# A change to a kernel

A Trainium2 kernel in Tile for eight cores. Each change is traced through the code before it is run; then its result is given, and at the end why.

## The inputs

From the reference program:

~~~python
D_MODEL = 1024
BATCH = 1
SEQ = 512
DEPTH = 1
GRID_W = 64
CTX_LEN = 256
N_FOURIER_GROUPS = 4
FOURIER_GROUP = 128
D_FOURIER = N_FOURIER_GROUPS * FOURIER_GROUP
D_RNN = D_MODEL
N_RNN_HEADS = 8
RNN_HEAD = D_RNN // N_RNN_HEADS
CONV_W = 4
CONV_LEFT = 2
LRU_C = 8.0
N_DIRS = 2
COL_F = D_FOURIER
COL_X = COL_F + D_RNN
COL_G = COL_X + D_RNN
COL_A = COL_G + D_MODEL
D_IN = COL_A + D_MODEL
N_EXPERTS = 16
CAPACITY_FACTOR = 2
D_EXPERT = 1536
N_MOD = 6
EPS = 1e-6
POS_MAX_PERIOD = 10000.0
kernel_name = 'hybrid_fourier_rglru_ec_moe_dit'
_drawn_inputs = setup_float32
def setup_float32(seed: int = 0) -> dict:
    key = jax.random.key(0)
    ks = jax.random.split(key, 24)
    f32 = jnp.float32
    def nrm(k, shape, fan_in):
        return jax.random.normal(k, shape, f32) * (fan_in ** -0.5)
    u = jax.random.uniform(ks[10], (DEPTH, N_DIRS, D_RNN), f32, 0.9, 0.999)
    s = u ** (1.0 / LRU_C)
    lru_lambda = jnp.log(s) - jnp.log1p(-s)
    return {
        'x': jax.random.normal(ks[0], (BATCH, SEQ, D_MODEL), f32),
        'c': jax.random.normal(ks[1], (BATCH, D_MODEL), f32),
        'ctx': jax.random.normal(ks[2], (BATCH, CTX_LEN, D_MODEL), f32),
        'c_ctx': jax.random.normal(ks[3], (D_MODEL,), f32),
        'w_ada': nrm(ks[4], (DEPTH, D_MODEL, N_MOD * D_MODEL), D_MODEL),
        'b_ada': 0.01 * jax.random.normal(ks[5], (DEPTH, N_MOD * D_MODEL), f32),
        'norm1_g': 1.0 + 0.02 * jax.random.normal(ks[6], (DEPTH, D_MODEL), f32),
        'norm2_g': 1.0 + 0.02 * jax.random.normal(ks[7], (DEPTH, D_MODEL), f32),
        'w_in': nrm(ks[8], (DEPTH, D_MODEL, D_IN), D_MODEL),
        'w_four': nrm(ks[9], (DEPTH, D_FOURIER, D_MODEL), D_FOURIER),
        'conv_w': nrm(ks[11], (DEPTH, CONV_W, D_RNN), CONV_W),
        'conv_b': 0.01 * jax.random.normal(ks[12], (DEPTH, D_RNN), f32),
        'lru_lambda': lru_lambda,
        'lru_wa': nrm(ks[13], (DEPTH, N_DIRS, N_RNN_HEADS, RNN_HEAD, RNN_HEAD), RNN_HEAD),
        'lru_ba': 0.01 * jax.random.normal(ks[14], (DEPTH, N_DIRS, D_RNN), f32),
        'lru_wi': nrm(ks[15], (DEPTH, N_DIRS, N_RNN_HEADS, RNN_HEAD, RNN_HEAD), RNN_HEAD),
        'lru_bi': 0.01 * jax.random.normal(ks[16], (DEPTH, N_DIRS, D_RNN), f32),
        'w_lru': nrm(ks[17], (DEPTH, D_RNN, D_MODEL), D_RNN),
        'w_out': nrm(ks[18], (DEPTH, D_MODEL, D_MODEL), D_MODEL),
        'w_router': nrm(ks[19], (DEPTH, D_MODEL, N_EXPERTS), D_MODEL),
        'w_gate_e': nrm(ks[20], (DEPTH, N_EXPERTS, D_MODEL, D_EXPERT), D_MODEL),
        'w_up_e': nrm(ks[21], (DEPTH, N_EXPERTS, D_MODEL, D_EXPERT), D_MODEL),
        'w_down_e': nrm(ks[22], (DEPTH, N_EXPERTS, D_EXPERT, D_MODEL), D_EXPERT),
        'final_g': 1.0 + 0.02 * jax.random.normal(ks[23], (D_MODEL,), f32),
    }
def setup_float32(seed=0):
    import zlib
    import numpy as np
    out = dict(_drawn_inputs(seed))
    spreads = {}
    factors = {'norm2_g': 5.38, 'conv_b': 3.648, 'lru_ba': 8.0, 'lru_bi': 8.0, 'final_g': 2.96}
    for name, (base, spread) in spreads.items():
        noise = np.random.default_rng([zlib.crc32(name.encode()), seed]).standard_normal(out[name].shape)
        drawn = base * np.exp(spread * noise) if base else spread * noise
        out[name] = __import__('jax').numpy.asarray(drawn.astype(out[name].dtype))
    for name, factor in factors.items():
        out[name] = (out[name] * factor).astype(out[name].dtype)
    return out
def setup_inputs():
    return {k: jnp.asarray(v).astype(jnp.bfloat16) for k, v in setup_float32(0).items()}
~~~

## The kernel

This version passes the check below. Parts that the changes do not touch are left out, as marked.

~~~python
import math
import numpy as np
import ml_dtypes
from concourse import mybir
import concourse.bass as bass
F32 = mybir.dt.float32
F32R = mybir.dt.float32r
BF = mybir.dt.bfloat16
F16 = mybir.dt.float16
ALU = mybir.AluOpType
AF = mybir.ActivationFunctionType
AX = mybir.AxisListType
G8 = [list(range(8))]
R8 = ("core_a", "core_b", "hbm")
DUMP = None
REC = None
WARM1 = 3
OFFS = {"crow": 256, "w_ada": 24576, "identb": 209728, "rows2": 121856, "x_sb": 61440, "pk16": 99328, "rows": 0, "ones": 209984, "epst": 211040,
    "onef": 208416, "wsrc": 198656, "ag1": 81920, "ag2": 202752, "fall": 77824, "qha": 36864, "qla": 45056, "ya": 53248, "la": 190464, "sqa": 210752,
    "x2a": 16384, "w_oc": 134144, "cs": 288, "ce": 320, "chl": 211104, "am1": 82944, "pkb": 139264, "gate": 211136, "wz_x": 181248, "ctx_sb": 93184,
    "lamc": 123968, "wai": 129024, "wz_f": 126976, "wz_g": 106496, "dtf": 186368, "wz_gf": 118784, "wz_gr": 97280, "wr8": 145408, "w_or": 179200,
    "w_four": 203776, "w_lru": 184320, "cols": 208928, "mhalf": 211072, "mod1": 83968, "AA": 123904, "wzr_x": 102400, "mask": 194560, "sq": 69632, "h": 0,
    "BB": 84096, "bhl": 210912, "zp0": 169984, "zp1": 205824, "idf": 207904, "cjunk": 81920, "cssq": 84160, "dgc": 120832, "wzr_f": 152576, "dg": 199680,
    "wzr_g": 114688, "war": 187904, "dft_c": 206880, "wzr_gf": 156672, "wzr_gr": 130048, "cst": 209440, "rsl": 192512, "hc": 81920, "spb": 172096, "spa":
    172064, "dft_t": 69632, "wg00": 160768, "wg01": 149504, "wg02": 90112, "wg03": 176128, "wg04": 173056, "wg05": 166912, "wg06": 163840, "wg07": 142336,
    "zb": 210976, "zt": 195584, "sA": 96256, "hba": 96384, "posrs": 210240, "poscs": 210496, "xs": 204800, "ztf": 84992, "ur": 102400, "wu00": 111616,
    "wu01": 108544, "wu02": 136192, "wu03": 120832, "wu04": 123904, "wu05": 93184, "fz": 88064, "thr0": 195584, "a0": 169984, "om0": 81920, "thr1":
    199680, "a1": 181248, "om1": 84992, "ztg": 67584, "ti0": 64512, "ti1": 61440, "am2": 96256, "h0": 195584, "gcs": 186368, "ge": 27648, "h1": 24576,
# ... lines 29 to 56 left out
def _hilo(a):
    hi = a.astype(ml_dtypes.bfloat16)
    lo = (a - hi.astype(np.float32)).astype(ml_dtypes.bfloat16)
    return hi, lo
def _tables():
    f = np.exp(-math.log(10000.0) * np.arange(256, dtype=np.float32) / 256).astype(np.float32)
    def emb(n):
        ang = (np.arange(n, dtype=np.float32)[:, None] * f).astype(np.float32)
        return np.concatenate([np.sin(ang), np.cos(ang)], -1).astype(np.float32)
# ... lines 66 to 69 left out
    selr = np.tile((np.arange(8)[:, None] == (t // 64)[None]), (2, 1)).astype(bf)
# ... lines 71 to 79 left out
    dft_c = np.tile(dft_c.astype(np.float16)[None], (2, 1, 1))
    tab["dft_t"] = np.concatenate([dft_t, dft_c], 2)
    return tab
def kernel(tc, ins, outs):
    nc = tc.nc
    V, S, P, T, D = nc.vector, nc.scalar, nc.gpsimd, nc.tensor, nc.sync
# ... lines 86 to 88 left out
    def dump(name, ap):
        if DUMP is not None:
            DUMP(nc, name, ap)
    with tc.sbuf_pool(name="pp", bufs=1) as pool, tc.psum_pool(name="ps", bufs=1) as psp, tc.manual_schedule():
        def sb(name, shape, dt=F32):
            if REC is not None:
                return REC(name, shape, dt, pool.tile(shape, dt, name=name, offset=0))
            return pool.tile(shape, dt, name=name, offset=OFFS[name])
        def ps(name, bank, shape=(128, 512), dt=F32):
            return psp.tile(list(shape), dt, name=name, offset=2048 * bank)
        def dma(eng, o, i):
            return eng.dma_start(out=o, in_=i)
        def bc(ap, shape):
            return ap.to_broadcast(shape)
        crow = sb("crow", [128, 2], BF)
        w_ada = sb("w_ada", [128, 6144], BF)
        S.dma_start(out=crow[:, 0:1], in_=ins["c"].rearrange("o (p a) -> (o p) a", a=1), allow_slow_non_contiguous=True)
        for i in range(2):
            dma(D, w_ada[:, 1024 * i:1024 * (i + 1)], ins["w_ada"][0][:, 1024 * i:1024 * (i + 1)])
        S.dma_start(out=crow[:, 1:2], in_=ins["c_ctx"].rearrange("(p a) -> p a", a=1), allow_slow_non_contiguous=True)
        S.preload_act_table_set("natural_log_exp_and_others")
        identb_t = sb("identb", [128, 128], BF)
        identb = lambda: identb_t[:]
        V.memset(identb_t[:], 0.0)
        P.affine_select(out=identb_t[:], in_=identb_t[:], compare_op=ALU.not_equal, fill=1.0, base=0, pattern=[[-1, 128]], channel_multiplier=1)
        rows = sb("rows", [64, 128], BF)
        rows2 = sb("rows2", [64, 128], BF)
        V.memset(rows2[:], 0.0)
        lamc = sb("lamc", [128, 2], BF)
        x_sb = sb("x_sb", [128, 4, 1024], BF)
        pk16 = sb("pk16", [16, 1536], BF)
# ... lines 120 to 137 left out
        V.memset(wsrc[:], 0.0)
        def warm(n, bank=7, cols=512):
            j = ps("warm", bank)
            for _ in range(n):
                T.matmul(j[:, 0:cols], ones[:], wsrc[:, 0:cols], start=True, stop=True)
        def gate_pe(ap, n, bank):
            j = ps("warm", bank)
            T.matmul(j[0:ap.shape[1], 0:4], ap, ap[:, 0:4], start=True, stop=True)
            warm(n, bank)
        AGP = "R p f -> S p R f"
        ag1 = sb("ag1", [128, 8, 32])
# ... lines 149 to 160 left out
        def send(dst, src, sem, pat=AGP, **kw):
            cc.remote_dma_broadcast_einops(dst, src, remote_sem=sem, repeat=pat, **kw)
        def recv(dst, sem):
            cc.wait_inc(sem, 16, acquire=[dst])
# ... lines 165 to 167 left out
        V.tensor_copy(cs[:], crow[:])
        V.tensor_scalar(ce[:], cs[:], -1.0, 80.0, ALU.mult, ALU.min)
        S.activation(ce[:], ce[:], AF.Exp)
        spa = sb("spa", [128, 2])
        spb = sb("spb", [128, 2])
        sA = sb("sA", [128, 2])
        hba = sb("hba", [128, 4])
# ... lines 175 to 181 left out
        for j in range(16):
            T.matmul(ap1[:, j], w_ada[:, 128 * j:128 * (j + 1)], chl[:].rearrange("p a b -> p (a b)"), start=True, stop=True)
        am1 = sb("am1", [128, 16, 2])
        V.tensor_reduce(am1[:].rearrange("p a b -> p (a b)"), ap1[:].rearrange("p j (n h) -> p (j n) h", h=2), AX.X, ALU.add)
        send(ag1[:], am1[:].rearrange("p a b -> p (a b)"), sm1)
        for h in range(2):
            hs = slice(64 * h, 64 * h + 64)
            V.tensor_copy(pkb[hs, 1024:1536].rearrange("p (a b) -> p a b", b=64), identb_t[hs, hs].rearrange("p (o b) -> p o b", o=1).to_broadcast([64, 8, 64]))
        gate = sb("gate", [128, 1])
        gate_i = P.memset(gate[:], 0.0)
        recv(ag1[:], sm1)
        w_in = ins["w_in"][0].rearrange("(k p) c -> p k c", p=128)
        wz = {}
        offs = {"x": pid * 128 + 512, "f": (pid // 2) * 128, "g": pid * 128 + 1536, "gf": pid * 128 + 2560, "gr": pid * 128 + 3584}
        def load_wz(nm):
            wz[nm] = sb("wz_" + nm, [128, 8, 128], BF)
            n = 4 if nm == "x" else 8
            return [dma(D, wz[nm][:, i:i + n], w_in[:, i:i + n, bass.ds(offs[nm], 128)]) for i in range(0, 8, n)][0]
        pkb_d()
        lx_i = load_wz("x")
        if True:
            tc.add_manual_dep(lx_i.ins, pkb_i.ins.name, mybir.DependencyInfo(mybir.DependencyClass.Sync, mybir.DependencyReason.DATA), reason="after the ada exchange")
# ... lines 204 to 211 left out
        V.memset(pkb[:, 0:512], 0.0)
        D.dma_start(out=lamc[:], in_=ins["lru_lambda"][0].rearrange("d p -> p d"), allow_slow_non_contiguous=True)
        wai = sb("wai", [128, 4, 128], BF)
        for d in range(2):
            dma(D, wai[:, 2 * d], ins["lru_wa"][0, d, 0])
            dma(D, wai[:, 2 * d + 1], ins["lru_wi"][0, d, 0])
        load_wz("f")
        load_wz("g")
        dtf = sb("dtf", [128, 3, 256], F16)
        dma(D, dtf[:].rearrange("p c t -> p (c t)"), tabs["dft_t"].rearrange("h p a -> h p a")[bass.ds(pid % 2, 1)].rearrange("h p a -> (h p) a"))
        dma(D, rows2[8:12, :], ins["conv_w"][0])
        dma(D, rows2[12:13, :], ins["conv_b"][:, :])
        dma(D, rows2[15:17, :], ins["lru_ba"][0])
        dma(D, rows2[17:19, :], ins["lru_bi"][0])
        dma(D, rows2[0:8, :], ins["final_g"].rearrange("(a b) -> a b", b=128))
        load_wz("gf")
        load_wz("gr")
        dma(D, w_ada[:, 2048:6144], ins["w_ada"][0][:, 2048:6144])
        posrs = sb("posrs", [16, 128], BF)
        poscs = sb("poscs", [128, 128], BF)
        wr = sb("wr", [128, 8, 16], BF)
        wr8 = sb("wr8", [8, 2048], BF)
        dma(D, wr8[:], ins["w_router"][0].rearrange("(k p) e -> k (p e)", p=128))
        w_or = sb("w_or", [128, 1024], BF)
        dma(D, w_or[:], ins["w_out"][0][bass.ds(pid * 128, 128), :])
        w_four = sb("w_four", [128, 4, 128], BF)
        dma(D, w_four[:], ins["w_four"][0].rearrange("(k p) e -> p k e", p=128))
        w_lru = sb("w_lru", [128, 8, 128], BF)
        dma(D, w_lru[:], ins["w_lru"][0].rearrange("(p k) e -> p k e", p=128))
        wts, wq = {}, []
        for e, nm in ((0, "g"), (0, "u"), (1, "g"), (0, "d"), (1, "u"), (1, "d")):
            for k in range((6, 4)[e] if nm == "d" else 8):
                wq.append((e, nm, k))
        wdma = []
        def wload(n, pace=4):
            for _ in range(min(n, len(wq))):
                e, nm, k = wq.pop(0)
                if nm == "d" and e == 1:
                    t = sb(f"w{nm}{e}{k}", [128, 12, 256], BF)
                    src = ins["w_down_e"][0, e].rearrange("(f p) d -> p f d", p=128)[:, :, 256 * k:256 * (k + 1)]
                    m, n = 12, 3
                elif nm == "d":
                    t = sb(f"w{nm}{e}{k}", [128, 2, 1024], BF)
                    src = ins["w_down_e"][0, e, 256 * k:256 * (k + 1), :].rearrange("(k p) d -> p k d", p=128)
                    m, n = 2, 2
                else:
                    t = sb(f"w{nm}{e}{k}", [128, 1536], BF)
                    src = ins["w_gate_e" if nm == "g" else "w_up_e"][0, e, 128 * k:128 * (k + 1), :]
                    m, n = 1536, 2
                for h in range(n):
                    sl_ = slice(h * m // n, (h + 1) * m // n)
                    i = dma(D, t[:, sl_], src[:, sl_])
                    if len(wdma) >= pace:
                        tc.add_manual_dep(i.ins, wdma[-pace].ins.name, mybir.DependencyInfo(mybir.DependencyClass.Sync, mybir.DependencyReason.DATA), reason="pace")
                    wdma.append(i)
                wts[e, nm, k] = t
        def xt(k, fill=(0, 0, 0)):
            p = ps(f"xt{k}", k % 4)
            pt, st = (pk16[:, 512:1024], pk16[:, 0:512]) if k < 4 else (pkb[:, 512:1024], pkb[:, 1024:1536])
            kk = k % 4
            T.matmul(p[:], pt[:, 128 * kk:128 * (kk + 1)], st, start=True, stop=False)
            for i in range(4):
                T.matmul(p[:, 128 * i:128 * (i + 1)], x_sb[:, i, 128 * k:128 * (k + 1)], identb(), start=False, stop=(i == 3))
                if i < 3:
                    warm(fill[i])
            return p
        def cxt(k2):
            p = ps(f"cxt{k2}", k2)
            for kk in range(2):
                for i in range(2):
                    for h in range(2):
                        T.matmul(p[:, 256 * kk + 128 * i:256 * kk + 128 * (i + 1)], ctx_sb[:, i, 128 * (2 * k2 + kk):128 * (2 * k2 + kk + 1)], dgc[:, i, h], start=(h == 0), stop=(h == 1))
            return p
        warm(3, cols=256)
        rt_ps = ps("rt_ps", 5, (128, 128))
        T.matmul(rt_ps[:, 0:64], rows[:], identb_t[0:64, 0:64], start=True, stop=True)
        xts = [xt(0, (2, 3, 1))]
        cols = sb("cols", [128, 128])
        V.tensor_copy(cols[:, 0:64], rt_ps[:, 0:64])
        xts += [xt(1)]
        xts += [xt(2), xt(3)]
        warm(2)
        cjunk = sb("cjunk", [128, 1024], BF)
        cssq = sb("cssq", [128, 2])
        dgc = sb("dgc", [128, 2, 2, 128], BF)
        mhalf = sb("mhalf", [128, 4])
        V.memset(mhalf[:], -0.5)
        V.memset(sqa[:, 8], 1024e-6)
        xs = sb("xs", [128, 4, 128], BF)
        mod1 = sb("mod1", [128, 16, 2])
        V.tensor_reduce(mod1[:].rearrange("p a b -> p (a b)"), ag1[:].rearrange("p r f -> p f r"), AX.X, ALU.add)
        AA = sb("AA", [128, 2, 8])
        BB = sb("BB", [128, 2, 8])
        for n in range(2):
            V.scalar_tensor_tensor(AA[:, n], mod1[:, 8:16, n], 1.0, cols[:, 8:16], ALU.add, ALU.add)
            V.tensor_tensor(AA[:, n], AA[:, n], cols[:, 48:56], ALU.mult)
        h = sb("h", [128, 8, 512], F32R)
        hc = sb("hc", [128, 8, 256], F32R)
        sq = sb("sq", [128, 8, 512], BF)
        ssq = ps("ssq", 4)
        zx = ps("zx", 6)
        zxc = ps("zxc", 7, (128, 256))
        rsl = sb("rsl", [128, 512])
        zp0 = sb("zp0", [128, 516], F32R)
        zp1 = sb("zp1", [128, 260], F32R)
        dg = sb("dg", [128, 4, 128], F32R)
        war = sb("war", [128, 4, 128], F32R)
        dft_c = sb("dft_c", [128, 256], F32R)
        dft_t = sb("dft_t", [128, 8, 256], F32R)
        wzr = {nm: sb("wzr_" + nm, [128, 8, 128], F32R) for nm in ("x", "f", "g", "gf", "gr")}
        def square(k):
            S.activation(sq[:, k], xts[k][:], AF.Square)
        def csquare(i):
            S.activation(cjunk[:], ctx_sb[:, i], AF.Square, accum_out=cssq[:, i:i + 1])
        def zmm1(p, nm, k, hh):
            T.matmul(p, wzr[nm][:, k], hh[:, k], start=(k == 0), stop=(k == 7))
        P.tensor_copy(wzr["x"][:, 0:4], wz["x"][:, 0:4])
        P.tensor_copy(wzr["x"][:, 4:8], wz["x"][:, 4:8])
        P.memset(mask[:], 1.0)
        P.affine_select(out=mask[:, 0:128], in_=mask[:, 0:128], compare_op=ALU.is_gt, fill=0.0, base=0, pattern=[[1, 128]], channel_multiplier=-1)
        square(0)
        square(1)
        square(2)
        square(3)
        cts = {}
        for k in range(8):
            if k == 3:
                csquare(0)
                csquare(1)
            if 3 <= k < 7:
                square(k + 1)
            if k == 6:
                S.activation(h[:, k], xts[k][:], AF.Copy, scale=AA[:, 0, k:k + 1])
            else:
                V.tensor_scalar(h[:, k], xts[k][:], AA[:, 0, k:k + 1], None, ALU.mult)
            if k == 1:
                bhl = sb("bhl", [128, 8, 2, 2], BF)
                for n in range(2):
                    V.tensor_tensor(BB[:, n], mod1[:, 0:8, n], cols[:, 0:8], ALU.add)
                    V.tensor_copy(bhl[:, :, n, 0], BB[:, n])
                    V.tensor_tensor(bhl[:, :, n, 1], BB[:, n], bhl[:, :, n, 0], ALU.subtract)
            if k == 2:
                P.tensor_scalar(zp0[:, 0:2], onef[:, 0:2], 0.0, None, ALU.mult)
                P.tensor_scalar(zp0[:, 514:516], onef[:, 0:2], 0.0, None, ALU.mult)
                P.tensor_scalar(zp1[:, 0:2], onef[:, 0:2], 0.0, None, ALU.mult)
                P.tensor_scalar(zp1[:, 258:260], onef[:, 0:2], 0.0, None, ALU.mult)
                P.tensor_copy(idf[:], identb_t[:])
            if k == 3:
                V.tensor_scalar(cssq[:], cssq[:], 1.0 / 1024, 1e-6, ALU.mult, ALU.add)
                P.tensor_tensor(cssq[:], cssq[:], mhalf[:, 0:2], ALU.pow)
            if k == 4:
                for i in range(2):
                    V.tensor_scalar(dgc[:, i, 0], identb(), cssq[:, i:i + 1], None, ALU.mult)
                    V.scalar_tensor_tensor(dgc[:, i, 1], identb(), cssq[:, i:i + 1], dgc[:, i, 0], ALU.mult, ALU.subtract)
            zmm1(zx[:], "x", k, h)
            T.matmul(ssq[:], ones[:], sq[:, k], start=(k == 0), stop=(k == 7))
            if k < 4:
                xts.append(xt(k + 4))
            elif k > 4:
                cts[k - 5] = cxt(k - 5)
        P.tensor_copy(wzr["f"][:], wz["f"][:])
        T.matmul(rt_ps[:, 64:128], rows2[:], identb_t[0:64, 0:64], start=True, stop=True)
        V.tensor_copy(cols[:, 64:128], rt_ps[:, 64:128])
        for kd in range(4):
            P.tensor_scalar(dg[:, kd], identf(), cols[:, 72 + kd:73 + kd], None, ALU.mult)
        P.tensor_copy(wzr["g"][:], wz["g"][:])
        P.tensor_copy(war[:], wai[:])
        P.tensor_copy(dft_c[:], dtf[:, 2])
        P.tensor_copy(wzr["gf"][:], wz["gf"][:])
        P.tensor_copy(wzr["gr"][:], wz["gr"][:])
        P.iota(cst[:, 0:64], pattern=[[1, 64]], base=0, channel_multiplier=0, allow_small_or_imprecise_dtypes=True)
        P.iota(cst[:, 64:68], pattern=[[-128, 4]], base=511, channel_multiplier=-1, allow_small_or_imprecise_dtypes=True)
        cc.remote_dma_broadcast_einops(w_oc[:], w_or[:], remote_sem=smw, rearrange="R p (S f) -> S p R f")
        S.activation(rsl[:], ssq[:], AF.Ln, bias=epst[:], scale=1.0 / 1024)
        S.activation(rsl[:], rsl[:], AF.Exp, scale=-0.5)
        for k in range(8):
            if k == 2:
                cts[3] = cxt(3)
            src = cts[k // 2][:, 256 * (k % 2):256 * (k % 2) + 256]
            if k == 5:
                S.activation(hc[:, k], src, AF.Copy, scale=AA[:, 1, k:k + 1])
            else:
                V.tensor_scalar(hc[:, k], src, AA[:, 1, k:k + 1], None, ALU.mult)
            zmm1(zxc[:], "x", k, hc)
            if k == 5:
                V.tensor_scalar(spb[:], lamc[:], -1.0, None, ALU.mult)
                V.tensor_tensor(spa[:], lamc[:], spb[:], ALU.min)
                S.activation(spa[:], spa[:], AF.Exp)
                S.activation(spa[:], spa[:], AF.Ln, bias=1.0)
        dq = dft_t[:].rearrange("p (c a) (t m) -> p c a t m", c=2, m=4)
        bq = dtf[:, 0:2].rearrange("p c (t m) -> p c t m", m=4)
        def turns(a):
            if a == 0:
                V.tensor_copy(dft_t[:].rearrange("p (c a) t -> p c a t", c=2)[:, :, 0], dtf[:, 0:2])
            for m in range(4 if a else 0):
                turn = a * m % 4
                if turn % 2 == 0:
                    V.tensor_scalar(dq[:, :, a, :, m], bq[:, :, :, m], (1.0, 0, -1.0)[turn], None, ALU.mult)
                else:
                    sg_ = 1.0 if turn == 1 else -1.0
                    V.tensor_scalar(dq[:, 0, a, :, m], bq[:, 1, :, m], sg_, None, ALU.mult)
                    V.tensor_scalar(dq[:, 1, a, :, m], bq[:, 0, :, m], -sg_, None, ALU.mult)
        zb = sb("zb", [128, 5, 2])
        zbp = {}
        def zbias(nms, bank):
            t = zbp[nms[0]] = ps("zb_ps" + nms[0], bank, (128, len(nms), 4))
            for c, nm in enumerate(nms):
                for k in range(8):
                    T.matmul(t[:, c], wz[nm][:, k], bhl[:, k].rearrange("p a b -> p (a b)"), start=(k == 0), stop=(k == 7))
        def zbred(ci, nm, n=1):
            V.tensor_reduce(zb[:, ci:ci + n], zbp[nm][:].rearrange("p c (n h) -> p c n h", h=2), AX.X, ALU.add)
        def zmm(p, nm, ks=range(8)):
            for k in ks:
                zmm1(p[:], nm, k, h)
        wload(8, 6)
        zbias(("x",), 2)
        zbias(("f", "g"), 3)
        z_f = ps("z_f", 5)
        zmm(z_f, "f", range(4))
        z_g = ps("z_g", 4)
        zbred(0, "x")
        zt = sb("zt", [128, 512])
        V.tensor_tensor(zt[:, 0:512], zx[:], rsl[:], ALU.mult)
        S.activation(zp1[:, 2:258], zxc[:], AF.Identity, bias=zb[:, 0, 1:2])
        S.activation(zp0[:, 2:514], zt[:, 0:512], AF.Identity, bias=zb[:, 0, 0:1])
        S.preload_act_table(AF.Tanh)
        zbred(1, "f", 2)
        V.tensor_scalar(spb[:], spb[:], 0.0, None, ALU.max)
        V.tensor_tensor(spa[:], spa[:], spb[:], ALU.add)
        V.tensor_scalar(sA[:], spa[:], -4.0, None, ALU.mult)
        V.tensor_scalar(hba[:], cols[:, 79:83], 0.5, None, ALU.mult)
        turns(0)
        turns(1)
        V.tensor_copy(posrs[:], pk16[:, bass.ds(pid * 128 + 512, 128)])
        V.tensor_copy(poscs[:], pkb[:, bass.ds(pid * 128, 128)])
        V.tensor_copy(xs[:], x_sb[:, :, bass.ds(pid * 128, 128)])
        cv = ps("cv", 0, (128, 1024))
        for k in range(4):
            T.matmul(cv[:, 512:1024], dg[:, k], zp0[:, k:k + 512], start=(k == 0), stop=(k == 3))
        for k in range(4):
            T.matmul(cv[:, 256:512], dg[:, k], zp1[:, k:k + 256], start=(k == 0), stop=(k == 3))
        zmm(z_f, "f", range(4, 8))
        ztf = sb("ztf", [128, 512])
        V.tensor_tensor(ztf[:], z_f[:], rsl[:], ALU.mult)
        ur = sb("ur", [128, 768], F32R)
        S.activation(ur[:], cv[:, 256:1024], AF.Identity, bias=cols[:, 76:77])
        wload(6)
        fz = sb("fz", [128, 512], F32R)
        V.tensor_scalar(fz[:], ztf[:], zb[:, 1, 0:1], None, ALU.add)
        turns(2)
        turns(3)
        gp = {}
        for nm, w, b in (("r0", 0, 2), ("r1", 2, 6), ("i0", 1, 0)):
            p = ps("g" + nm, b, (128, 1024))
            T.matmul(p[:, 512:1024], war[:, w], ur[:, 256:768], start=True, stop=True)
            T.matmul(p[:, 256:512], war[:, w], ur[:, 0:256], start=True, stop=True)
            gp[nm] = p
        a_, om, ti = {}, {}, {}
        for d in range(2):
            t = sb(f"thr{d}", [128, 768])
            a_[d] = sb(f"a{d}", [128, 768])
            om[d] = sb(f"om{d}", [128, 768])
            S.activation(t[:], gp[f"r{d}"][:, 256:1024], AF.Tanh, bias=hba[:, d:d + 1], scale=0.5)
            S.activation(a_[d][:], t[:], AF.Exp, bias=sA[:, d:d + 1], scale=sA[:, d:d + 1])
            P.tensor_tensor(om[d][:], a_[d][:], a_[d][:], ALU.mult)
            if d == 0:
                p = ps("gi1", 2, (128, 1024))
                T.matmul(p[:, 512:1024], war[:, 3], ur[:, 256:768], start=True, stop=True)
                T.matmul(p[:, 256:512], war[:, 3], ur[:, 0:256], start=True, stop=True)
                gp["i1"] = p
        zmm(z_g, "g")
        ztg = sb("ztg", [128, 512])
        V.tensor_tensor(ztg[:], z_g[:], rsl[:], ALU.mult)
        for d in range(2):
            ti[d] = sb(f"ti{d}", [128, 768])
            S.activation(ti[d][:], gp[f"i{d}"][:, 256:1024], AF.Tanh, bias=hba[:, 2 + d:3 + d], scale=0.5)
        S.preload_act_table(AF.Sqrt)
        for d in range(2):
            V.tensor_scalar(om[d][:], om[d][:], 1.0, 1.0, ALU.min, ALU.subtract)
            V.scalar_tensor_tensor(ti[d][:], ti[d][:], 1.0, ur[:].bitcast(F32), ALU.add, ALU.mult)
        gcs = sb("gcs", [128, 4, 256], F32R)
        gcp = {}
        for j in range(2):
            p = gcp[j] = ps(f"gc{j}", 6 + j, (128, 2, 256))
            for i in range(2):
                T.matmul(p[:, i], fz[:, 128 * (2 * j + i):128 * (2 * j + i + 1)], dft_c[:], start=True, stop=True)
        ap2 = ps("ap2", 1, (128, 32, 2))
        for j in range(32):
            T.matmul(ap2[:, j], w_ada[:, 2048 + 128 * j:2048 + 128 * (j + 1)], chl[:, 0], start=True, stop=True)
        am2 = sb("am2", [128, 32])
        V.tensor_reduce(am2[:], ap2[:], AX.X, ALU.add)
        zbias(("gf", "gr"), 0)
        z_gf = ps("z_gf", 5)
        zmm(z_gf, "gf")
        z_gr = ps("z_gr", 4)
        zmm(z_gr, "gr")
        for d in range(2):
            S.activation(om[d][:], om[d][:], AF.Sqrt, scale=-0.25)
        V.tensor_tensor(ti[0][:], ti[0][:], om[0][:], ALU.mult)
        h0 = sb("h0", [128, 768])
        h1 = sb("h1", [128, 768])
        P.tensor_tensor(ti[1][:], ti[1][:], om[1][:], ALU.mult)
        send(ag2[:], am2[:], sm2)
        V.tensor_tensor_scan(h0[:], a_[0][:], ti[0][:], 0.0, ALU.mult, ALU.add)
        ge = sb("ge", [128, 512])
        for j in range(2):
            S.activation(gcs[:, 2 * j:2 * j + 2], gcp[j][:], AF.Copy)
        S.preload_act_table(AF.Gelu_apprx_tanh)
        S.activation(ge[:], ztg[:], AF.Gelu_apprx_tanh, bias=zb[:, 2, 0:1])
        V.tensor_tensor_scan(h1[:, 0:256][:, ::-1], a_[1][:, 0:256][:, ::-1], ti[1][:, 0:256][:, ::-1], 0.0, ALU.mult, ALU.add)
        V.tensor_tensor_scan(h1[:, 256:768][:, ::-1], a_[1][:, 256:768][:, ::-1], ti[1][:, 256:768][:, ::-1], h1[:, 0:1], ALU.mult, ALU.add)
# ... lines 523 to 542 left out
        hzb = sb("hzb", [128, 2])
        zbred(3, "gf", 2)
        V.tensor_scalar(hzb[:], zb[:, 3:5, 0], 0.5, None, ALU.mult)
        zt_, th = {}, {}
        for i, (nm, p) in enumerate((("gf", z_gf), ("gr", z_gr))):
            zt_[nm] = sb("zt_" + nm, [128, 512])
            V.tensor_tensor(zt_[nm][:], p[:], rsl[:], ALU.mult)
            th[nm] = sb("th_" + nm, [128, 512])
            S.activation(th[nm][:], zt_[nm][:], AF.Tanh, bias=hzb[:, i:i + 1], scale=0.5)
        worT = sb("worT", [128, 8, 128], BF)
        for j in range(2):
            p = ps(f"wo{j}", 2 - j, (128, 4, 128))
            for i in range(4):
                k = 4 * j + i
                T.matmul(p[:, i], w_or[:, 128 * k:128 * (k + 1)], identb(), start=True, stop=True)
            S.activation(worT[:, 4 * j:4 * j + 4], p[:], AF.Copy)
        xsl_ps = ps("xsl_ps", 3)
        T.matmul(xsl_ps[:], posrs[:], pk16[:, 0:512], start=True, stop=False)
        T.matmul(xsl_ps[:], poscs[:], pkb[:, 1024:1536], start=False, stop=False)
        for i in range(4):
            T.matmul(xsl_ps[:, 128 * i:128 * (i + 1)], xs[:, i], identb(), start=False, stop=(i == 3))
        wr_ps = ps("wr_ps", 6, (128, 16, 8))
        for e in range(16):
            T.matmul(wr_ps[:, e], wr8[:].rearrange("k (p e) -> k e p", e=16)[:, e], identb_t[0:8, 0:8], start=True, stop=True)
        V.tensor_copy(wr[:], wr_ps[:].rearrange("p e k -> p k e"))
        xsl = sb("xsl", [128, 512])
# ... lines 569 to 573 left out
        mod2 = sb("mod2", [128, 32])
        V.tensor_reduce(mod2[:], ag2[:].rearrange("p r f -> p f r"), AX.X, ALU.add)
        V.tensor_tensor(mod2[:], mod2[:], cols[:, 16:48], ALU.add)
        g1h = sb("g1h", [128, 8])
        V.tensor_scalar(g1h[:], mod2[:, 0:8], 0.5, None, ALU.mult)
        A2 = sb("A2", [128, 8])
        V.scalar_tensor_tensor(A2[:], mod2[:, 16:24], 1.0, cols[:, 56:64], ALU.add, ALU.mult)
        awr = sb("awr", [128, 8, 16])
        gwr = sb("gwr", [128, 8, 16])
# ... lines 583 to 596 left out
        V.tensor_copy(slc[:, 0:1], g1h[:, bass.ds(pid, 1)])
        V.tensor_copy(slc[:, 1:2], cols[:, bass.ds(pid + 64, 1)])
        dd = sb("dd", [128, 2, 128])
        for i in range(2):
            V.tensor_scalar(dd[:, i], identf(), slc[:, i:i + 1], None, ALU.mult)
        V.scalar_tensor_tensor(y[:], th["gf"][:], 1.0, yf[:], ALU.add, ALU.mult)
        warm(6, bank=2)
        yr = ps("yr", 1)
        for k in range(8):
            T.matmul(yr[:], w_lru[:, k], qha[:, k], start=(k == 0), stop=False)
        bc_ps = ps("bc_ps", 2, (128, 2, 128))
        for i in range(2):
            T.matmul(bc_ps[:, i], onef[:], dd[:, i], start=True, stop=True)
        bcb = sb("bcb", [128, 2, 128])
        V.tensor_copy(bcb[:], bc_ps[:])
# ... lines 612 to 624 left out
        for i in range(4):
            T.matmul(lx_ps[:, i], xsl[:, 128 * i:128 * (i + 1)], awrs[:], start=True, stop=True)
        lx = sb("lx", [128, 4, 16])
        S.activation(lx[:], lx_ps[:], AF.Copy)
        warm(6, bank=0)
        y2 = sb("y2", [128, 512])
        yb = sb("yb", [128, 512], BF)
# ... lines 632 to 636 left out
        vv = sb("vv", [128, 16])
        V.tensor_reduce(vv[:], v_ps[:].rearrange("p (h e) -> p e h", h=2), AX.X, ALU.add)
        bwr = sb("bwr", [128, 16])
        V.tensor_reduce(bwr[:], bw_ps[:].rearrange("p (h e) -> p e h", h=2), AX.X, ALU.add)
        ly_ps = ps("ly_ps", 2, (128, 4, 16))
        for i in range(4):
            T.matmul(ly_ps[:, i], y[:, 128 * i:128 * (i + 1)], vv[:], start=True, stop=True)
        lp = sb("lp", [128, 4, 16])
        V.tensor_tensor(lp[:], ly_ps[:], lx[:], ALU.add)
# ... lines 646 to 651 left out
        for i in range(4):
            T.matmul(x2p[i][:], xsl[:, 128 * i:128 * (i + 1)], identf(), start=True, stop=False)
        warm(2, bank=1)
        for i in range(4):
            for k in range(8):
                T.matmul(x2p[i][:], ya[:, k, 128 * i:128 * (i + 1)], wos[:, k], start=False, stop=(k == 7))
            S.activation(junk[:], x2p[i][:], AF.Square, accum_out=sqp[:, i:i + 1])
        warm(8, bank=1)
        S.preload_act_table(AF.Exp)
        lg = sb("lg", [128, 4, 16])
        x2f = sb("x2f", [128, 4, 128])
        x2b = sb("x2b", [128, 4, 128], BF)
        for i in range(4):
            V.tensor_copy(x2b[:, i], x2p[i][:])
        V.tensor_reduce(lg[:].rearrange("p a b -> p (a b)"), la[:].rearrange("p r f -> p f r"), AX.X, ALU.add)
        for i in range(4):
            S.activation(x2f[:, i], x2p[i][:], AF.Copy)
# ... lines 669 to 672 left out
        recv(sqa[:, 0:8], sms)
        if True:
            V.tensor_reduce(rs2[:], sqa[:].rearrange("p r f -> p f r"), AX.X, ALU.add)
            gate_pe(rs2[:], 4, 3)
            P.tensor_tensor(rs2[:], rs2[:], mhalf[:], ALU.pow)
# ... lines 678 to 681 left out
            mx = sb("mx", [128, 4])
            V.tensor_reduce(mx[:], lg[:], AX.X, ALU.max)
            gate_pe(mx[:], 2, 3)
            ex4 = lambda ap: ap.rearrange("p (a o) -> p a o", o=1).to_broadcast([128, 4, 16])
            V.tensor_tensor(lg[:], lg[:], ex4(mx[:]), ALU.subtract)
            sc = sb("sc", [128, 4, 16])
            S.activation(sc[:], lg[:], AF.Exp)
            S.preload_act_table(AF.Silu)
            V.tensor_scalar(rs2[:], rs2[:], 32.0, None, ALU.mult)
            sm = sb("sm", [128, 4])
            V.tensor_reduce(sm[:], sc[:], AX.X, ALU.add)
            V.reciprocal(sm[:], sm[:])
            V.tensor_tensor(so[:], sc[:, :, bass.ds(pid * 2, 2)], sm[:].rearrange("p (a o) -> p a o", o=1).to_broadcast([128, 4, 2]), ALU.mult)
            rsb = []
            for e in range(2):
                sp_ = ps(f"sp{e}", (0, 7)[e])
                for i in range(4):
                    T.matmul(sp_[:, 128 * i:128 * (i + 1)], so[:, i, e:e + 1].to_broadcast([128, 128]), identf(), start=True, stop=True)
                rsb.append(sp_)
                if e == 0:
                    warm(4, bank=3)
            recv(x2a[:], smx)
            cctx.__exit__(None, None, None)
# ... lines 705 to 712 left out
        def ranks(e):
            for j in range(4):
                V.scalar_tensor_tensor(cmp[:, e, j, 128 * j:512], rsb[e][:, 128 * j:512], so[:, j, e:e + 1], mask[:, 0:512 - 128 * j], ALU.is_le, ALU.mult, accum_out=rsum[:, e, j:j + 1])
            V.tensor_tensor(rsum[:, e], cst[:, 64:68], rsum[:, e], ALU.subtract)
        def place(e):
            rk_ps = ps(f"rk_ps{e}", 2 + e, (128, 4))
            for i in range(4):
                for j in range(i + 1):
                    T.matmul(rk_ps[:, i:i + 1], cmp[:, e, j, 128 * i:128 * (i + 1)], ones[:, 0:1], start=(j == 0), stop=(j == i))
            if e == 0:
                warm(2, bank=1)
            V.tensor_tensor(rk[:, e], rk_ps[:], rsum[:, e], ALU.add)
            for i in (3, 0, 1, 2):
                (P if i == 3 else V).tensor_scalar(pg[:, e, i], cst[:, 0:64], rk[:, e, i:i + 1], rs2[:, i:i + 1], ALU.is_equal, ALU.mult)
        def gather(e):
            for c in range(4):
                p = ps(f"xg{e}{c}", c, (128, 2, 64))
                for k in (2 * c, 2 * c + 1):
                    for i in range(4):
                        T.matmul(p[:, k % 2], x2a[:, k, 128 * i:128 * (i + 1)], pg[:, e, i], start=(i == 0), stop=(i == 3))
                for k in (2 * c, 2 * c + 1):
                    if c % 2:
                        V.tensor_scalar(xg[:, e, k], p[:, k % 2], A2[:, k:k + 1], mod2[:, 8 + k:9 + k], ALU.mult, ALU.add)
                    else:
                        S.activation(xg[:, e, k], p[:, k % 2], AF.Identity, scale=A2[:, k:k + 1], bias=mod2[:, 8 + k:9 + k])
        hid = sb("hid", [128, 2, 12, 64], BF)
        oT = sb("oT", [128, 8, 128], BF)
# ... lines 740 to 753 left out
        def ffn_out(e):
            wd = lambda f, dk: wts[e, "d", dk // 2][:, f, 128 * (dk % 2):128 * (dk % 2) + 128] if e else wts[e, "d", f // 2][:, f % 2, 128 * dk:128 * (dk + 1)]
            for h, (a, b) in enumerate(((0, 4), (4, 6)) if e else ((0, 4), (4, 8))):
                po = ps(f"po{e}{h}", h, (128, b - a, 64))
                for f0, f1 in ((0, 8), (8, 12)) if h == 0 else ((0, 12),):
                    for dk in range(a, b):
                        for f in range(f0, f1):
# ... lines 761 to 775 left out
        def os_out(j):
            a, b = ((0, 4), (4, 6), (6, 8))[j]
            p = ps(f"os_ps{j}", (2, 3, 1)[j], (128, b - a, 128))
            for i in range(a, b):
                T.matmul(p[:, i - a], oT[:, i], identb(), start=True, stop=True)
            if j == 2:
                V.tensor_scalar(os_[:, a:b], p[:], gs[:], None, ALU.mult)
            else:
                S.activation(os_[:, a:b], p[:], AF.Copy, scale=gs[:])
        ranks(0)
# ... lines 786 to 797 left out
        for i in range(4):
            T.matmul(pct_ps[:, 128 * i:128 * (i + 1)], p01[:, i], identb(), start=True, stop=True)
        gs_ps = ps("gs_ps", 3, (128, 2))
        for i in range(4):
# ... lines 802 to 826 left out
        recv(oa[:], smo)
        warm(8, bank=0)
        x3 = sb("x3", [128, 4, 128])
        x3g = sb("x3g", [128, 4, 128], BF)
        sq3 = sb("sq3", [128, 4])
        py = [ps(f"py{i}", 4 + i, (128, 128)) for i in range(4)]
# ... lines 833 to 845 left out
        for i in range(4):
            if i % 2 == 0:
                r2 = rs3[:, i:i + 2]
                recv(sq3a[i // 2][:], (sms3a, sms3b)[i // 2])
                V.tensor_reduce(r2, sq3a[i // 2][:].rearrange("p r f -> p f r"), AX.X, ALU.add)
                S.activation(r2, r2, AF.Sqrt, bias=epst[:], scale=1.0 / 1024)
                V.reciprocal(r2, r2)
            recv(x3a[i][:], smx3[i])
            dst, src = of[:, i].rearrange("p (r f) -> p r f", r=8), x3a[i][:]
            for h in range(2 if i == 0 else 1):
                g = slice(4 * h, 4 * h + 4) if i == 0 else slice(0, 8)
                V.tensor_scalar(dst[:, g], src[:, g], rs3[:, i:i + 1], None, ALU.mult)
                dma(D, out[0, 128 * i:128 * (i + 1), 128 * g.start:128 * g.stop], of[:, i, 128 * g.start:128 * g.stop])
        cctx.__exit__(None, None, None)
~~~

## The check

Each version is built for the chip and then run in the instruction-level simulator with its race detector on. The run must end, and the outputs must be finite and agree with the reference within bounds. A version can fail by a data race, a semaphore race, a deadlock, NaN or inf, wrong values, a read of memory that it has not written, or a refusal by the build. The simulator fills memory that was never written with NaN and refuses most reads of bytes that still belong to an earlier tile. Tile gives a tile its slot at its first write; tiles of one tag take their slots in the order in which the code first writes them, while other ready work may be reordered; a deadlock over slots is found when the kernel is built.

## Change 1, to the kernel above

~~~diff
--- before.py
+++ after.py
@@ -283,7 +283,7 @@
                         T.matmul(p[:, 256 * kk + 128 * i:256 * kk + 128 * (i + 1)], ctx_sb[:, i, 128 * (2 * k2 + kk):128 * (2 * k2 + kk + 1)], dgc[:, i, h], start=(h == 0), stop=(h == 1))
             return p
         warm(3, cols=256)
-        rt_ps = ps("rt_ps", 5, (128, 128))
+        rt_ps = ps("rt_ps", 5, (128, 132))
         T.matmul(rt_ps[:, 0:64], rows[:], identb_t[0:64, 0:64], start=True, stop=True)
         xts = [xt(0, (2, 3, 1))]
         cols = sb("cols", [128, 128])
@@ -333,6 +333,15 @@
         square(1)
         square(2)
         square(3)
+        zb = sb("zb", [128, 5, 2])
+        zbp = {}
+        def zbias(nms, bank):
+            t = zbp[nms[0]] = ps("zb_ps" + nms[0], bank, (128, len(nms), 4)) if bank != 5 else rt_ps[:, 128:132].rearrange("p (c f) -> p c f", c=1)
+            for c, nm in enumerate(nms):
+                for k in range(8):
+                    T.matmul(t[:, c], wz[nm][:, k], bhl[:, k].rearrange("p a b -> p (a b)"), start=(k == 0), stop=(k == 7))
+        def zbred(ci, nm, n=1):
+            V.tensor_reduce(zb[:, ci:ci + n], zbp[nm][:].rearrange("p c (n h) -> p c n h", h=2), AX.X, ALU.add)
         cts = {}
         for k in range(8):
             if k == 3:
@@ -367,37 +376,50 @@
             T.matmul(ssq[:], ones[:], sq[:, k], start=(k == 0), stop=(k == 7))
             if k < 4:
                 xts.append(xt(k + 4))
-            elif k > 4:
+            if k == 5:
+                T.matmul(rt_ps[:, 64:128], rows2[:], identb_t[0:64, 0:64], start=True, stop=True)
+            if k > 4:
                 cts[k - 5] = cxt(k - 5)
         P.tensor_copy(wzr["f"][:], wz["f"][:])
-        T.matmul(rt_ps[:, 64:128], rows2[:], identb_t[0:64, 0:64], start=True, stop=True)
-        V.tensor_copy(cols[:, 64:128], rt_ps[:, 64:128])
         for kd in range(4):
             P.tensor_scalar(dg[:, kd], identf(), cols[:, 72 + kd:73 + kd], None, ALU.mult)
+        P.tensor_copy(war[:], wai[:])
         P.tensor_copy(wzr["g"][:], wz["g"][:])
-        P.tensor_copy(war[:], wai[:])
         P.tensor_copy(dft_c[:], dtf[:, 2])
         P.tensor_copy(wzr["gf"][:], wz["gf"][:])
         P.tensor_copy(wzr["gr"][:], wz["gr"][:])
         P.iota(cst[:, 0:64], pattern=[[1, 64]], base=0, channel_multiplier=0, allow_small_or_imprecise_dtypes=True)
         P.iota(cst[:, 64:68], pattern=[[-128, 4]], base=511, channel_multiplier=-1, allow_small_or_imprecise_dtypes=True)
         cc.remote_dma_broadcast_einops(w_oc[:], w_or[:], remote_sem=smw, rearrange="R p (S f) -> S p R f")
+        V.tensor_copy(cols[:, 64:128], rt_ps[:, 64:128])
+        zbias(("x",), 5)
         S.activation(rsl[:], ssq[:], AF.Ln, bias=epst[:], scale=1.0 / 1024)
         S.activation(rsl[:], rsl[:], AF.Exp, scale=-0.5)
         for k in range(8):
             if k == 2:
                 cts[3] = cxt(3)
             src = cts[k // 2][:, 256 * (k % 2):256 * (k % 2) + 256]
-            if k == 5:
+            if k in (3, 5, 7):
                 S.activation(hc[:, k], src, AF.Copy, scale=AA[:, 1, k:k + 1])
             else:
                 V.tensor_scalar(hc[:, k], src, AA[:, 1, k:k + 1], None, ALU.mult)
             zmm1(zxc[:], "x", k, hc)
-            if k == 5:
-                V.tensor_scalar(spb[:], lamc[:], -1.0, None, ALU.mult)
-                V.tensor_tensor(spa[:], lamc[:], spb[:], ALU.min)
-                S.activation(spa[:], spa[:], AF.Exp)
-                S.activation(spa[:], spa[:], AF.Ln, bias=1.0)
+            if k == 0:
+                zbred(0, "x")
+            if k == 2:
+                zt = sb("zt", [128, 512])
+                V.tensor_tensor(zt[:, 0:512], zx[:], rsl[:], ALU.mult)
+        S.activation(zp0[:, 2:514], zt[:, 0:512], AF.Identity, bias=zb[:, 0, 0:1])
+        S.activation(zp1[:, 2:258], zxc[:], AF.Identity, bias=zb[:, 0, 1:2])
+        V.tensor_scalar(spb[:], lamc[:], -1.0, None, ALU.mult)
+        V.tensor_tensor(spa[:], lamc[:], spb[:], ALU.min)
+        S.activation(spa[:], spa[:], AF.Exp)
+        S.activation(spa[:], spa[:], AF.Ln, bias=1.0)
+        cv = ps("cv", 0, (128, 1024))
+        for k in range(4):
+            T.matmul(cv[:, 512:1024], dg[:, k], zp0[:, k:k + 512], start=(k == 0), stop=(k == 3))
+        for k in range(4):
+            T.matmul(cv[:, 256:512], dg[:, k], zp1[:, k:k + 256], start=(k == 0), stop=(k == 3))
         dq = dft_t[:].rearrange("p (c a) (t m) -> p c a t m", c=2, m=4)
         bq = dtf[:, 0:2].rearrange("p c (t m) -> p c t m", m=4)
         def turns(a):
@@ -411,31 +433,13 @@
                     sg_ = 1.0 if turn == 1 else -1.0
                     V.tensor_scalar(dq[:, 0, a, :, m], bq[:, 1, :, m], sg_, None, ALU.mult)
                     V.tensor_scalar(dq[:, 1, a, :, m], bq[:, 0, :, m], -sg_, None, ALU.mult)
-        zb = sb("zb", [128, 5, 2])
-        zbp = {}
-        def zbias(nms, bank):
-            t = zbp[nms[0]] = ps("zb_ps" + nms[0], bank, (128, len(nms), 4))
-            for c, nm in enumerate(nms):
-                for k in range(8):
-                    T.matmul(t[:, c], wz[nm][:, k], bhl[:, k].rearrange("p a b -> p (a b)"), start=(k == 0), stop=(k == 7))
-        def zbred(ci, nm, n=1):
-            V.tensor_reduce(zb[:, ci:ci + n], zbp[nm][:].rearrange("p c (n h) -> p c n h", h=2), AX.X, ALU.add)
         def zmm(p, nm, ks=range(8)):
             for k in ks:
                 zmm1(p[:], nm, k, h)
         wload(8, 6)
-        zbias(("x",), 2)
-        zbias(("f", "g"), 3)
         z_f = ps("z_f", 5)
-        zmm(z_f, "f", range(4))
         z_g = ps("z_g", 4)
-        zbred(0, "x")
-        zt = sb("zt", [128, 512])
-        V.tensor_tensor(zt[:, 0:512], zx[:], rsl[:], ALU.mult)
-        S.activation(zp1[:, 2:258], zxc[:], AF.Identity, bias=zb[:, 0, 1:2])
-        S.activation(zp0[:, 2:514], zt[:, 0:512], AF.Identity, bias=zb[:, 0, 0:1])
         S.preload_act_table(AF.Tanh)
-        zbred(1, "f", 2)
         V.tensor_scalar(spb[:], spb[:], 0.0, None, ALU.max)
         V.tensor_tensor(spa[:], spa[:], spb[:], ALU.add)
         V.tensor_scalar(sA[:], spa[:], -4.0, None, ALU.mult)
@@ -445,12 +449,9 @@
         V.tensor_copy(posrs[:], pk16[:, bass.ds(pid * 128 + 512, 128)])
         V.tensor_copy(poscs[:], pkb[:, bass.ds(pid * 128, 128)])
         V.tensor_copy(xs[:], x_sb[:, :, bass.ds(pid * 128, 128)])
-        cv = ps("cv", 0, (128, 1024))
-        for k in range(4):
-            T.matmul(cv[:, 512:1024], dg[:, k], zp0[:, k:k + 512], start=(k == 0), stop=(k == 3))
-        for k in range(4):
-            T.matmul(cv[:, 256:512], dg[:, k], zp1[:, k:k + 256], start=(k == 0), stop=(k == 3))
-        zmm(z_f, "f", range(4, 8))
+        zbias(("f", "g"), 3)
+        zmm(z_f, "f")
+        zbred(1, "f", 2)
         ztf = sb("ztf", [128, 512])
         V.tensor_tensor(ztf[:], z_f[:], rsl[:], ALU.mult)
         ur = sb("ur", [128, 768], F32R)
~~~

### Trace

1. The hunks, in order:
   - `rt_ps`: bank 5, width 128 to 132 fp32.
   - `zb`, `zbp`, `zbias`, `zbred` are defined before the k loop; `zbias` with bank 5 uses `rt_ps[:, 128:132]` reshaped.
   - In the k loop, `elif k > 4` becomes `if k > 4`, and the `rows2` matmul into `rt_ps[:, 64:128]` moves to k = 5.
   - After the loop, `V.tensor_copy(cols[:, 64:128], ...)` moves below the Pool block, next to a new `zbias(("x",), 5)`; `war` and `wzr["g"]` swap.
   - In the `hc` loop, ScalarE takes k = 3, 5, 7; `zbred(0, "x")` runs at k = 0 and `zt` at k = 2. The `zp0`, `zp1`, `spb`/`spa` and `cv` work follows the loop.
   - The old `zbias`/`zbred`/`zt`/`zp`/`cv` places go; `zbias(("f", "g"), 3)`, an unsplit `zmm(z_f, "f")` and `zbred(1, "f", 2)` come after `turns(1)` and the three copies.

2. Does `rt_ps` still fit its bank? 132 × 4 = 528 bytes, under 2048. Columns 0:64, 64:128 and 128:132 are disjoint. The Trainium skill's PSUM page says that a start matmul clears the written-bits over the whole bank but leaves the data. The groups here close one after another: two single-matmul transposes, then the eight-step `zbias` group. No group is open when another starts, so the cleared bits harm none.

3. Is the view legal? `rt_ps[:, 128:132].rearrange("p (c f) -> p c f", c=1)` has shape 128×1×4. `t[:, 0]` is 128×4, which matches the four columns of `bhl[:, k]`. `zbp["x"][:]` indexes that view whole, and `n h` splits 4 into 2×2, so the output `zb[:, 0:1]` is 128×1×2. The shapes agree.

4. The k loop. For k < 4 `xt(k + 4)` runs as before; k = 4 does nothing; k = 5, 6, 7 issue `cxt(0)`, `cxt(1)`, `cxt(2)`. The `elif` to `if` change alters no trip. The `rows2` transpose at k = 5 reads rows loaded by DMAs that come earlier in the code, and the zeroing memset is earlier still. `bhl` is written at k = 1, before its use by `zbias`.

5. Who writes `cols[:, 72:76]` before they are read? The tile `cols` is first written by `V.tensor_copy(cols[:, 0:64], rt_ps[:, 0:64])`. The loops ahead of the `dg` loop use columns 0:16 and 48:56 only (`cols[:, 8:16]`, `cols[:, 48:56]`, `cols[:, 0:8]`). Then the new order reads:
   - `P.tensor_copy(wzr["f"][:], wz["f"][:])`
   - `P.tensor_scalar(dg[:, kd], identf(), cols[:, 72 + kd:73 + kd], None, ALU.mult)` for kd = 0 to 3, columns 72, 73, 74, 75
   - the remaining Pool copies and iotas, then the broadcast of `w_oc`
   - `V.tensor_copy(cols[:, 64:128], rt_ps[:, 64:128])`

   The writer of columns 64:128 now stands after their reader. Before the change it stood directly ahead of the `dg` loop.

6. Could scheduling put the copy first after all? Dependencies follow the order of the code. At the moment the `dg` reads are recorded, columns 64:128 of `cols` have no earlier writer, so no wait is attached for VectorE. The later copy overlaps columns 72:76 and is a write after those reads, so it has to wait for the Pool instructions. The matmul at k = 5 fills only `rt_ps`, which does not fill `cols`. The read therefore precedes the write by construction, not by a race, since the write is ordered behind it.

7. Could those bytes hold something from an earlier tile? `cols` lies at offset 208928, 128 × 4 = 512 bytes, up to 209440, where `cst` begins. `onef` at 208416 ends at 208928 if it is 128 fp32 wide. No printed offset shows another tile in columns 64:128 ahead of `cols`, and lines left out do not name `cols` before its creation. So the bytes at 209216 to 209232 were never written: the simulator has NaN there. Pool reads them as a pointer scalar.

8. How far it would travel: `dg` would be identity times NaN; it feeds `cv` and `ur`, hence both scans. The earlier event is the read itself, of unwritten memory by `dg`'s first trip.

9. The moved PSUM places. `cv` in banks 0 and 1 is now issued right after the `hc` loop. `cts[0]` and `cts[1]` in those banks are read at k = 0 to 3, ahead in the code, so the reuse waits on those reads. `zb_psf` in bank 3 follows the reads of `cts[3]` at k = 6 and 7. `z_f` takes bank 5 from `rt_ps` only at `zmm(z_f, "f")`, after both the `cols` copy and `zbred(0, "x")`. Nothing breaks there.

10. Values on ScalarE. `zp0` needs `zt` (k = 2) and `zb[:, 0]` (k = 0), and `zp1` needs the finished `zxc`; all are earlier in the code. `rsl` is complete before `zt`. The chain `spb`, `spa` min, Exp, Ln keeps its order, and the max and `sA` still come later, after the Tanh preload. `wzr["f"]` and the `dtf` readers keep their writers. `war` and `wzr["g"]` write different tiles and have no dependence on each other.

11. `zbred(1, "f", 2)` comes after `zbias(("f", "g"), 3)` and before `fz` reads `zb[:, 1, 0:1]`. `hba` reads columns 79:83 and `ur` uses column 76, both below the moved copy, so only `dg` lost its writer.

12. Weighing: the single fault is certain on every schedule. Pool's four `dg` multiplications read `cols[:, 72:76]` while the only line that fills them comes later and must wait for them. The forecast is a failure on reading never-written memory, with NaN downstream as its consequence if the read itself were let through.

Verdict before the run: it reads memory that it has not written, or goes out of bounds (chance of passing: 3 in 100).

### Result

The version read memory that it had not written, or went out of bounds.

~~~text
concourse.bass_interp.WorkerFailure: Worker process crashed during simulation: 1 (exit code 1), 2 (exit code 1), 3 (exit code 1), 4 (exit code 1), 5 (exit code 1), 6 (exit code 1), 7 (exit code 1), 8 (exit code 1)
Worker 1 raised RuntimeError: Attempt to read data for sbuf tensor cols_273 (id: 56) accessed memory that's uninitialized
(The other workers' errors are in this exception's `raised`, and on stderr.)
~~~

## Trying a fix

Step 5 of the trace found this fault: the message's uninitialized `cols_273` is the tile `cols`, of which the `dg` loop reads columns 72 to 75. The repair must place the `cols[:, 64:128]` copy ahead of that loop; the `rows2` matmul can stay at k = 5.

~~~diff
--- before.py
+++ after.py
@@ -382,4 +382,5 @@
                 cts[k - 5] = cxt(k - 5)
         P.tensor_copy(wzr["f"][:], wz["f"][:])
+        V.tensor_copy(cols[:, 64:128], rt_ps[:, 64:128])
         for kd in range(4):
             P.tensor_scalar(dg[:, kd], identf(), cols[:, 72 + kd:73 + kd], None, ALU.mult)
@@ -392,5 +393,4 @@
         P.iota(cst[:, 64:68], pattern=[[-128, 4]], base=511, channel_multiplier=-1, allow_small_or_imprecise_dtypes=True)
         cc.remote_dma_broadcast_einops(w_oc[:], w_or[:], remote_sem=smw, rearrange="R p (S f) -> S p R f")
-        V.tensor_copy(cols[:, 64:128], rt_ps[:, 64:128])
         zbias(("x",), 5)
         S.activation(rsl[:], ssq[:], AF.Ln, bias=epst[:], scale=1.0 / 1024)
~~~

Each `dg` multiplication now has an earlier writer of its column and waits for it. The copy keeps its place among VectorE's instructions, since only Pool work and the broadcast stood between, and it still precedes `zbias` in bank 5. No tile or count is added. The remaining risk is a fault that the first read hid, in the reshaped `rt_ps` view or the earlier `zt` and `cv`; their shapes, offsets and bank reuse agree, so a pass is likely. Chance of passing: 90 in 100.

The patched version passed the check.

The pass confirms that the moved copy supplies the `dg` columns, and shows no second fault behind the first read; the patched version was not run on a chip. The patch cures the fault. It gives up only the copy's later place in the code: the `rows2` matmul at k = 5, the early `zbias(("x",), 5)` and the moved `cv` all stay. Restoring the `dg` loop's writer by moving that loop below the copy would be another place to mend; it was not tried.

## Why change 1 failed

The rule that decides is that a read depends only on writers traced before it. It comes from the way waits are recorded, in the order of the code: a copy traced after a read waits for that read, and never supplies it. Before the change, the copy's place directly ahead of the `dg` loop gave Pool a writer to wait for.

A chip would be harmed too (not run). By the code, `dg` would be the identity scaled by whatever those SBUF bytes held instead of by the convolution weights, and `cv`, `ur` and both scans would be computed from it.

The trace in hindsight. The forecast was right, by the real cause. Step 5 decided it, and step 6 rightly excluded a race, since the late copy is ordered behind the reads.

Step 7's address recounts: 208928 + 64 × 4 + 8 × 4 = 209216, and four columns end at 209232. Its claim about earlier tiles there rested partly on left-out lines and on an assumed width of `onef`; the message settles it as uninitialized memory.

The doubts closed in steps 2, 3 and 9, over the `rt_ps` view in bank 5 and the moved `cv`, concern lines that the patched version keeps, so its pass bears them out in the simulator.

To carry over. When a change moves a copy that fills part of a tile, list every reader of exactly those columns on all engines and check that each still stands after the copy in the code; an earlier write to other columns of the tile does not cover them.
